# A change to a kernel

A Trainium2 kernel in Tile. Each change is traced through the code before it is run; then its result is given, and at the end why.

## The inputs

From the reference program:

~~~python
D_MODEL = 1024
BATCH = 1
SEQ = 1024
DEPTH = 2
N_MIXERS = 2
CONV_WIDTH = 3
HEAD_DIM = 64
N_Q_HEADS = D_MODEL // HEAD_DIM
N_KV_HEADS = 4
GROUP = N_Q_HEADS // N_KV_HEADS
WINDOW = 128
BLOCK = 128
D_FF = ((8 * D_MODEL // 3 + 255) // 256) * 256
QKV_WIDTH = (N_Q_HEADS + 2 * N_KV_HEADS) * HEAD_DIM
N_CONV_LAYERS = (DEPTH + 1) // 2
N_ATTN_LAYERS = DEPTH // 2
EPS = 1e-6
kernel_name = "hybrid_shortconv_swa_sink_alibi_swiglu"
_drawn_inputs = setup_inputs
def setup_inputs(seed: int = 0) -> dict:
    key = jax.random.key(seed)
    ks = jax.random.split(key, 14)
    f32 = jnp.float32
    d = D_MODEL
    def w(k, shape, fan_in):
        return jax.random.normal(k, shape, f32) * (fan_in ** -0.5)
    return {
        "x": jax.random.normal(ks[0], (BATCH, SEQ, d), f32),
        "conv_w_in": w(ks[1], (N_CONV_LAYERS, d, 3 * d), d),
        "conv_w": w(ks[2], (N_CONV_LAYERS, CONV_WIDTH, d), CONV_WIDTH),
        "conv_w_out": w(ks[3], (N_CONV_LAYERS, d, d), d),
        "attn_w_qkv": w(ks[4], (N_ATTN_LAYERS, d, QKV_WIDTH), d),
        "attn_q_gain": 1.0 + 0.05 * jax.random.normal(ks[5], (N_ATTN_LAYERS, HEAD_DIM), f32),
        "attn_k_gain": 1.0 + 0.05 * jax.random.normal(ks[6], (N_ATTN_LAYERS, HEAD_DIM), f32),
        "attn_sinks": 0.5 * jax.random.normal(ks[7], (N_ATTN_LAYERS, N_Q_HEADS), f32),
        "attn_w_o": w(ks[8], (N_ATTN_LAYERS, N_Q_HEADS * HEAD_DIM, d), N_Q_HEADS * HEAD_DIM),
        "norm_mixer": 1.0 + 0.05 * jax.random.normal(ks[9], (DEPTH, d), f32),
        "norm_ffn": 1.0 + 0.05 * jax.random.normal(ks[10], (DEPTH, d), f32),
        "ffn_w_gate_up": w(ks[11], (DEPTH, d, 2 * D_FF), d),
        "ffn_w_down": w(ks[12], (DEPTH, D_FF, d), D_FF),
    }
def setup_inputs(seed=0):
    import zlib
    import numpy as np
    out = dict(_drawn_inputs(seed))
    spreads = {}
    factors = {'attn_q_gain': 6.288, 'attn_k_gain': 6.275, 'attn_sinks': 200.0}
    for name, (base, spread) in spreads.items():
        noise = np.random.default_rng([zlib.crc32(name.encode()), seed]).standard_normal(out[name].shape)
        drawn = base * np.exp(spread * noise) if base else spread * noise
        out[name] = __import__('jax').numpy.asarray(drawn.astype(out[name].dtype))
    for name, factor in factors.items():
        out[name] = (out[name] * factor).astype(out[name].dtype)
    return out
~~~

## The kernel

This version passes the check below. Parts that the changes do not touch are left out, as marked.

~~~python
import heapq
from collections import deque
from contextlib import ExitStack
from types import SimpleNamespace
import concourse.bass as bass
import concourse.tile as tile
from concourse import mybir
from concourse._compat import with_exitstack
F32 = mybir.dt.float32
F32R = mybir.dt.float32r
AF = mybir.ActivationFunctionType
ALU = mybir.AluOpType
P = 128
D = 1024
T = 1024
NK = D // P
NB = T // P
HD = 64
NH = 16
DFF = 2816
NF = DFF // P
# ... lines 22 to 24 left out
NKV = 4
# ... lines 26 to 40 left out
GROUP = 4
# ... lines 42 to 48 left out
def trunk_kernel(ctx: ExitStack, tc: tile.TileContext, xT, small, table, w_in, w_out, w_kv, w_q, w_o, w_gu, w_dn, out):
    nc = tc.nc
    sb = ctx.enter_context(tc.tile_pool(name="sb", bufs=1))
# ... lines 52 to 55 left out
    def slot(tag, shape=(P, D), dtype=F32, bufs=1):
        uid[0] += 1
        return sb.tile(list(shape), dtype, tag=tag, name=f"{tag}_{uid[0]}", bufs=bufs)
# ... lines 59 to 61 left out
    def open_ends():
# ... lines 63 to 66 left out
        ends["pool"] = ends["stack"].enter_context(
            tc.tile_pool(name=f"pe{uid[0]}", bufs=1, space=bass.MemoryType.PSUM)
# ... lines 69 to 72 left out
    def bank(tag):
# ... lines 74 to 77 left out
        if tag in ("acc0", "acc1"):
            return ends["pool"].tile([P, 512], F32, tag=tag, name=f"{tag}_{uid[0]}", bufs=1)
        return pm.tile([P, 512], F32, tag=tag, name=f"{tag}_{uid[0]}", bufs=1)
    def plain(ap):
        return ap.bitcast(F32)
    class Weights:
        def __init__(self, tags=None):
            self.tags = tags
            self.raw = slot(tags[0]) if tags else slot("WR", bufs=2)
            self.hi = self.lo = None
        def alloc(self):
            if self.tags:
                self.hi, self.lo = (slot(t, dtype=F32R) for t in self.tags[1:])
                return
            self.hi = slot("WH", dtype=F32R, bufs=2)
            self.lo = slot("WL", dtype=F32R, bufs=2)
        def load(self, src, k0, n):
            c = slice(k0 * P, (k0 + n) * P)
            nc.sync.dma_start(self.raw[:, c].rearrange("p (k c) -> p k c", c=P), src)
        def load_pairs(self, src, k0, n):
            c = slice(k0 * P, (k0 + n) * P)
            p = slice(k0 // 2 * P, (k0 + n + 1) // 2 * P)
# ... lines 100 to 103 left out
        def split(self, k0, n, hi_eng, lo_eng):
            c = slice(k0 * P, (k0 + n) * P)
            if self.hi is None:
                self.alloc()
            if hi_eng is act:
                act.copy(self.hi[:, c], self.raw[:, c])
            else:
                hi_eng.tensor_copy(self.hi[:, c], self.raw[:, c])
            lo_eng.tensor_tensor(self.lo[:, c], self.raw[:, c], plain(self.hi)[:, c], ALU.subtract)
    def load_w(src, n, hi_eng=act, lo_eng=dve):
        w = Weights()
        w.load(src, 0, n)
        w.split(0, n, hi_eng, lo_eng)
        return w
    SPARE = ("P0", "P1")
    class Acc:
        def __init__(self, tags=("acc", "acc")):
            self.parts = [(bank(tags[h]), slice(h * 512, h * 512 + 512)) for h in range(len(tags))]
        def half(self, h):
            return self.parts[h][0]
    def product_step(ps, w, xs, k, first, last):
        wh = w.hi[:, k * P : (k + 1) * P]
        wl = w.lo[:, k * P : (k + 1) * P]
        for j in (0, 1):
            for h in (0, 1):
                c = slice(h * 512, h * 512 + 512)
                pe.matmul(ps.half(h), wh, xs[:, j, c], start=first and j == 0, stop=False)
            yield
        for h in (0, 1):
            c = slice(h * 512, h * 512 + 512)
# ... lines 134 to 139 left out
    def product_by_halves(ps, w, operands, n, chunk):
        i = 0
        for k0 in range(0, n, chunk):
            for h in (0, 1):
                c = slice(h * 512, h * 512 + 512)
                if k0 == 0:
                    ps.parts.append((bank("acc"), c))
                for k in range(k0, k0 + chunk):
                    kc = slice(k * P, (k + 1) * P)
                    for j, (wp, xp) in enumerate(((w.hi, 0), (w.hi, 1), (w.lo, 0))):
# ... lines 150 to 169 left out
    for tag in ("WR", "WH", "WL"):
        slot(tag, bufs=2)
# ... lines 172 to 181 left out
    def finish_x(stage, m, first, hi_eng=act, ss_eng=pool, parts=1):
# ... lines 183 to 187 left out
        cs = [slice(i * D // parts, (i + 1) * D // parts) for i in range(parts)]
        for c in cs:
            if hi_eng is act:
# ... lines 191 to 193 left out
        for c in cs:
            dve.scalar_tensor_tensor(xs[:, 1, c], X[m][:, c], g, plain(xs[:, 0, c]), ALU.mult, ALU.subtract)
# ... lines 196 to 198 left out
        else:
            sq = slot(("G2", "G11")[m % 2])
            act.activation(sq, X[m], AF.Square)
            ss_eng.tensor_tensor(state["ss"], state["ss"], sq, ALU.add)
    def rsqrt(y, m, shape):
        t = slot("rs_t", shape, bufs=2)
# ... lines 205 to 208 left out
        dve.tensor_scalar(t, t, -0.5, 1.5, ALU.mult, ALU.add)
        dve.tensor_tensor(y, y, t, ALU.mult)
    def token_r():
        r = slot("r", (P, NB))
        m = slot("rs_m", (P, NB))
        for h in range(2):
            c = slice(h * 4, h * 4 + 4)
# ... lines 216 to 219 left out
    def token_mean(h, m):
# ... lines 221 to 224 left out
        dve.tensor_scalar(m, ps[:, 0:4], 1.0 / D, EPS, ALU.mult, ALU.add)
    def token_r_rows():
        ss = state["ss"]
        one = slot("s0", (P, P), F32R)
        dve.memset(plain(one), 1.0)
        hi, lo = slot("G3", dtype=F32R), slot("G4", dtype=F32R)
        m, t, rb = slot("G2"), slot("G5"), slot("G0")
        for h in range(2):
            c = slice(h * 512, h * 512 + 512)
            act.copy(hi[:, c], ss[:, c])
            dve.tensor_tensor(lo[:, c], ss[:, c], plain(hi)[:, c], ALU.subtract)
            ps = bank(("P2", "P3")[h])
            pe.matmul(ps, one, hi[:, c], start=True, stop=False)
            pe.matmul(ps, one, lo[:, c], start=False, stop=True)
            dve.tensor_scalar(m[:, c], ps, 1.0 / D, EPS, ALU.mult, ALU.add)
# ... lines 240 to 243 left out
            dve.scalar_tensor_tensor(rb[:, c], t[:, c], 1.5, rb[:, c], ALU.add, ALU.mult)
        return rb
    def add_x(m, ps):
        for src, c in ps.parts:
            dve.tensor_tensor(X[m][:, c], src, X[m][:, c], ALU.add)
# ... lines 249 to 256 left out
    def conv_layer():
# ... lines 258 to 263 left out
        def load_parts(k, n):
            load_b(k, n)
            wx.load_pairs(w_in[2 * NK], k, n)
            wc.load_pairs(w_in[NK], k, n)
        def load_x(k, c=slice(0, D)):
# ... lines 269 to 271 left out
        dve.memset(plain(zero), 0.0)
# ... lines 273 to 275 left out
        load_x(0, slice(0, 512))
        load_b(0, 1)
        load_x(0, slice(512, D))
# ... lines 279 to 281 left out
        load_parts(1, 1)
        for k in range(NK):
            if 0 < k < NK - 1:
                load_x(k + 1)
                if k % 2:
                    load_parts(k + 1, 2)
            if k == 4:
                nc.sync.dma_start(cst[:, C_SINK:], small[:, C_SINK:])
            if k < 2 or k % 2 == 0:
                n = 1 if k < 2 else 2
                for w in (wb, wx, wc):
                    w.split(k, n, act, dve)
# ... lines 294 to 300 left out
        for k in range(0, NK, 2):
            wc1.split(k, 2, act, dve)
        line = Line()
        at = line.at
        line.end = -2 * 18 * MM
# ... lines 306 to 310 left out
        def mean():
# ... lines 312 to 316 left out
            dve.tensor_scalar(r["m"], ps[:, 0:NB], 1.0 / D, EPS, ALU.mult, ALU.add)
# ... lines 318 to 348 left out
        in_sums = [tc.dram_tile((4, P, 4 * P), F32, name=f"s0_{u}") for u in range(GROUP)]
        for u in range(GROUP):
            it = {}
            at(-30.0 + u, load_pair, it, f"A{2 + u}", *sources(u))
            at((-9.0, -5.5, 3.5, 6.0)[u], sums_in_place, it, 0, 4)
            at((-6.4, -2.9, 6.1, 8.6)[u], store_sums, it, in_sums[u])
        kept = {name: tc.dram_tile((P, T), F32, name=f"in_{name}") for name in ("b0", "x0", "c0", "c1")}
# ... lines 356 to 369 left out
        def t_sum(out_, a, b):
            dve.tensor_tensor(out_(), a(), b(), ALU.subtract)
        def part(p, odd, h):
            return lambda: X[2 * p + odd][:, halves[h]]
        def t2(p):
            def get():
                if p // 2 not in T2:
                    T2[p // 2] = slot("WL", (P, 2, HALF), bufs=2)
# ... lines 378 to 412 left out
        def taps(j, h, u_of, t):
# ... lines 414 to 419 left out
            def add(s):
                a = max(c.start, s)
                y = Y[j][:, a : c.stop]
                dve.scalar_tensor_tensor(y, u_of()[:, a - s : c.stop - s], w[2 - s], y, ALU.mult, ALU.add)
            at(t, first)
            at(t + 0.8, add, 1)
            at(t + 0.85, add, 2)
# ... lines 427 to 429 left out
        def unit_product(u, k, tag, direct):
# ... lines 431 to 450 left out
            def add(x):
                dve.tensor_tensor(x(), get(), x(), ALU.add)
            s3 = lambda: units[u, "s3"]
            flat = lambda: units[u, "sa"]
            def c22():
                dve.tensor_tensor(s3(), units[u, "b"], s3(), ALU.add)
            if k == 0:
                def f():
                    units[u, "sa"] = slot(sa_tags[u])
                    act.copy(sa(0), get())
                at(t + 0.05, f)
            if k == 1:
                at(t + 0.05, add, lambda: sa(0))
                if kind == "cc" and direct:
                    at(t + 0.8, gate, j, 0, lambda: sa(0))
            if k == 2:
                if direct:
                    at(t + 0.05, lambda: act.copy(sa(1), get()))
                else:
                    at(t + 0.05, add, lambda: sa(1))
            if k == 3 and direct:
                def f():
                    units[u, "s3"] = slot(f"s{u % 2}", (P, HALF))
                    act.copy(s3(), get())
# ... lines 475 to 478 left out
            if k == 3 and not direct:
                at(t + 0.05, add, s3)
                if kind == "bx":
                    at(t + 0.8, lambda: dve.tensor_tensor(sa(1), s3(), sa(1), ALU.mult))
            if k == 5 and not direct:
                def f():
                    if u in (2, 3):
                        units[u, "s3"] = X[2 * u - 2 - 2 * (u == 2)][:, lo_half]
                    else:
                        units[u, "s3"] = slot(f"s{u % 2}", (P, HALF))
                    act.copy(s3(), get())
                at(t + 0.05, f)
                at(t + 0.1, add, lambda: sa(1))
            if k == 6 and not direct:
                at(t + 0.05, lambda: act.copy(sa(1), get()))
            if k == 6 and direct:
                at(t + 0.05, add, lambda: sa(1))
# ... lines 496 to 518 left out
        def unit_weights(u, t):
            it = {}
            srcs = sources(u)
            def load1():
                units[u, "w1"] = slot("WR", (P, 2, 4 * P), bufs=2)
                nc.sync.dma_start(units[u, "w1"], srcs[0])
            def load2():
                units[u, "w2"] = slot("WH", (P, 2, 4 * P), bufs=2)
                nc.sync.dma_start(units[u, "w2"], srcs[1])
            def first():
                a, b = (slot("WL", (P, 2, 4 * P), bufs=2) for _ in range(2))
# ... lines 530 to 556 left out
        def back(name, tag, t):
            def load():
                R[name] = slot(tag)
                nc.sync.dma_start(R[name], kept[name])
            def mult(h):
                dve.tensor_tensor(R[name][:, halves[h]], R[name][:, halves[h]], rows[h], ALU.mult)
            at(t, load)
# ... lines 564 to 569 left out
        back("x0", "X0", t + 41.0)
# ... lines 571 to 578 left out
        def split_z(j, tag, h, t):
            it = {}
            def hi():
                if z[j] is None:
                    z[j] = pair_slot(tag)
                it["steps"] = split_steps(z[j][:, 0, halves[h]], z[j][:, 1, halves[h]], Y[j][:, halves[h]])
                it["steps"][0]()
            at(t, hi)
            at(t + 0.7, lambda: it["steps"][1]())
        def load_again(m, t):
            def load():
                X[m] = slot(f"X{m}")
                load_x(m)
            at(t, load)
# ... lines 593 to 618 left out
            line=line,
            lead_in=lead_in,
            slots=(
                ("XS0", "XS1"),
                ("XS2", "XS3"),
                ("XS4", "XS5"),
                ("A0", "A1"),
                ("XS6", "XS7"),
                ("A2", "A3"),
                ("A4", "A5"),
            ),
        )
        return line, mixer
    xres = [tc.dram_tile((P, T), F32, name=f"xres{m}") for m in range(NK)]
# ... lines 633 to 638 stand in the diff
        def __init__(self):
            self.end = 0.0
            self.parts = []
            self.heap = []
            self.n = 0
        def at(self, t, f, *args):
            self.n += 1
            heapq.heappush(self.heap, (t, self.n, f, args))
        def work(self, n, f, *args):
            self.parts.append((self.end, f, args))
            self.end += n * MM
        def until(self, t):
            while self.heap and self.heap[0][0] <= t + 1e-6:
                _, _, f, args = heapq.heappop(self.heap)
# ... lines 653 to 658 left out
    def sums_of(a11, a12, a21, a22, s2, s3, s1, s4):
        return [
            lambda: dve.tensor_tensor(s3, a11, a21, ALU.subtract),
            lambda: dve.tensor_tensor(s2, a22, s3, ALU.subtract),
            lambda: dve.tensor_tensor(s4, a12, s2, ALU.subtract),
            lambda: dve.tensor_tensor(s1, a21, a22, ALU.add),
        ]
    def weight_sums(dst, w1, w2, j0, n, raw_tag, sum_tag, line=None, t=0.0):
        c = slice(j0 * P, (j0 + n) * P)
        it = {}
        def load():
            raw = slot(raw_tag, (P, 2, 2, 2 * P), bufs=2 if raw_tag == "WL" else 1)[:, :, :, 0 : n * P]
            nc.sync.dma_start(raw[:, 0], w1[:, :, c])
            nc.sync.dma_start(raw[:, 1], w2[:, :, c])
# ... lines 673 to 678 stand in the diff
        def store():
            nc.gpsimd.dma_start(dst[:, :, c].rearrange("s p c -> p s c"), it["s"])
        if line is None:
            load()
            add()
# ... lines 684 to 691 stand in the diff
            nc.sync.dma_start(it["raw"][:, i], w)
    def sums_in_place(it, i=0, n=2):
        raw = it["raw"]
        a11, a12, a21, a22 = raw[:, 0, 0], raw[:, 0, 1], raw[:, 1, 0], raw[:, 1, 1]
        for o, a, b, op in (
            (a11, a11, a21, ALU.subtract),
            (a21, a21, a22, ALU.add),
            (a22, a22, a11, ALU.subtract),
            (a12, a12, a22, ALU.subtract),
        )[i : i + n]:
            dve.tensor_tensor(o, a, b, op)
    def store_sums(it, dst):
        nc.gpsimd.dma_start(dst.rearrange("s p c -> p s c"), it["raw"].rearrange("p w e c -> p (w e) c"))
    def split_steps(out_hi, out_lo, raw, lo_eng=dve):
        return (
            lambda: act.copy(out_hi, raw),
            lambda: lo_eng.tensor_tensor(out_lo, raw, plain(out_hi), ALU.subtract),
        )
    def scheme(line, ring_tags):
        at = line.at
        units = {}
        def rooms(tags):
            out_ = []
            for tag in tags:
                if tag in ("WH", "WL"):
                    out_.append(lambda tag=tag: (slot(tag, (P, 2, 4 * P), F32R, bufs=2), tag))
# ... lines 718 to 730 left out
        def load_raw(it, src, n):
            raw = slot(("WR", "WH")[raws["n"] % 2], (P, 4 * P), bufs=2)[:, 0 : n * P]
# ... lines 733 to 735 left out
        def split_granule(it, raw_of, n, room, t, lo_eng=dve):
            def hi():
                w, it["tag"] = room()
                it["w"] = w
                raw = raw_of()
                it["steps"] = split_steps(w[:, 0, 0 : n * P], w[:, 1, 0 : n * P], raw, lo_eng)
                it["steps"][0]()
            at(t, hi)
            at(t + 0.8, lambda: it["steps"][1]())
        def granule_work(it, n, ops_of, j, bank_of, start, stop, cut=1):
            for e in range(n):
                last = stop and e == n - 1
                def three(e=e, last=last):
# ... lines 749 to 751 left out
                    c = slice(e * P, (e + 1) * P)
                    parts = cut if last else 1
                    for i in range(parts):
                        q = slice(i * HALF // parts, (i + 1) * HALF // parts)
# ... lines 756 to 759 left out
        def ring_granule(n, ops_of, j, bank_of, start, stop, src=None, raw_of=None, room=None, split=True, lo_eng=dve, cut=1):
            it = {}
            t = line.end
            if src is not None:
                at(t - LEAD - 7.0, load_raw, it, src, n)
                raw_of = lambda: it["raw"]
            if split:
                split_granule(it, raw_of, n, room or ring_room, t - LEAD, lo_eng)
            granule_work(it, n, ops_of, j, bank_of, start, stop, cut)
            if split and room is None:
# ... lines 770 to 777 left out
        return SimpleNamespace(
# ... lines 779 to 788 left out
    def operands_of(line, slots):
        B = {k: [] for k in range(KINDS)}
        def put(k, p, src, t, lo_eng=dve):
            it = {}
            def hi():
                if not B[k]:
                    B[k] = [slot(tag, (P, 2, 2, HALF), F32R) for tag in slots[k]]
                o = B[k][p // 2][:, p % 2]
                it["steps"] = split_steps(o[:, 0, :], o[:, 1, :], src(), lo_eng)
                it["steps"][0]()
            line.at(t, hi)
            line.at(t + 0.9, lambda: it["steps"][1]())
        return B, put
    def channel_mixer(layer, next_stage, src_of, operands, raw_tags, extra_tags, slots, line, lead_in):
        at = line.at
        n_op = NK
        tail = n_op * 3 * MM
        unit = 12 * MM
        tools = scheme(line, [f"G{(3 + i) % RING}" for i in range(RING)])
        units, rooms, ring, ring_room = tools.units, tools.rooms, tools.ring, tools.ring_room
        load_raw, split_granule, granule_work = tools.load_raw, tools.split_granule, tools.granule_work
# ... lines 810 to 835 stand in the diff
            c = slice(h * HALF, h * HALF + HALF)
            if (h, m) not in tails:
                tag = ("P0", "P2", "P1")[m % 3] if layer and h == 0 else "acc"
                tails[h, m] = tail_weights(h, m, line.end), bank_at(("tail", h, m), "x", tag)
            w, get = tails[h, m]
            for k in ks:
                def three(k=k):
                    hi, lo = w()
                    xs = operands[k]
                    ps = get()
                    kc = slice(k * P, (k + 1) * P)
                    pe.matmul(ps, hi[:, kc], xs[:, 0, c], start=k == 0, stop=False, skip_group_check=True)
                    pe.matmul(ps, hi[:, kc], xs[:, 1, c], start=False, stop=False, skip_group_check=True)
                    pe.matmul(ps, lo[:, kc], xs[:, 0, c], start=False, stop=k == n_op - 1, skip_group_check=True)
                line.work(3, three)
        def tail_item(h, m, k0=0):
            c = slice(h * HALF, h * HALF + HALF)
            tail_part(h, m, range(k0, n_op))
            get = tails[h, m][1]
            t = line.end
            def square():
                if layer and h == 0 and m == 0:
                    units["sq"] = slot("A2", (P, 3, HALF))
                if m == 0:
                    state["ss", h] = units["sq"][:, 2] if layer and h == 0 else slot(f"s{h}", (P, HALF))
                    act.activation(state["ss", h], X[m][:, c], AF.Square)
                else:
                    if layer and h == 0:
# ... lines 864 to 867 left out
            at(t + 0.05, lambda: dve.tensor_tensor(X[m][:, c], get(), X[m][:, c], ALU.add))
            at(t + 0.8, square)
            at(t + 0.9, lambda: nc.gpsimd.dma_start(xres[m][:, c], X[m][:, c]))
            if m:
                at(t + 1.6, lambda: dve.tensor_tensor(state["ss", h], state["ss", h], units["sq", h, m], ALU.add))
        B, put = operands_of(line, slots)
        def half_chain(h, t):
# ... lines 875 to 880 left out
            def guess():
                v["m"] = slot("hr_m", (P, NB, 2), bufs=2)[:, 0:4, 0]
                v["r"] = slot("hr_t", (P, NB, 2), bufs=2)[:, 0:4, 0]
                dve.tensor_scalar(v["m"], v["ps"][:, 0:4], 1.0 / D, EPS, ALU.mult, ALU.add)
# ... lines 885 to 893 left out
        def scale(h, m):
            c = slice(h * HALF, h * HALF + HALF)
            g0 = C_GAIN + (1 if layer == 0 else 3) * NK
# ... lines 897 to 900 left out
        for m in range(NK):
            n = first_items.get((0, m), 0)
            begin1 += (n_op - n) * 3 * MM if n < n_op else 0.0
        origin = begin1 - 8 * tail
        begin2 = begin1 + 8 * tail
        for h in (0, 1):
            for m in range(NK):
                if first_items.get((h, m), 0) < n_op:
                    tail_item(h, m, first_items.get((h, m), 0))
        whole = len(raw_tags) == GROUP
        early = {(k, u): {} for k in range(3 if whole else 2) for u in range(GROUP)}
# ... lines 912 to 917 left out
        def load_first(u):
# ... lines 919 to 921 left out
            nc.sync.dma_start(pairs[u]["raw"][:, 0], w_gu[layer, u])
        for u in range(GROUP):
            if whole:
                t = (origin + 4.0, origin + 12.0, begin1 + 1.0, begin1 + 8.0)[u]
                at(t, load_pair, pairs[u], raw_tags[u], w_gu[layer, u], w_gu[layer, NF + u])
                ts = (t + 8.0, t + 10.0, t + 18.0)
                at(t + 12.0, sums_in_place, pairs[u], 0)
                at(t + (15.2 if u == 3 else 14.0), sums_in_place, pairs[u], 2)
                at(t + (16.7 if u == 3 else 15.5), store_sums, pairs[u], first_sums[layer][u])
# ... lines 931 to 933 left out
            for k in range(len(ts)):
                split_granule(early[k, u], lambda u=u, k=k: first_raw(u, k), 4, extra_rooms[u] if k == 2 else ring_room, ts[k])
# ... lines 936 to 950 left out
        def sum_t1(p):
            b11, b12, b21, b22 = t_lo(p)
            dve.tensor_tensor(b11, b12, b11, ALU.subtract)
        def sum_t2(p):
            if p % 2 == 0:
                T2[p // 2] = slot("WL", (P, 2, HALF), bufs=2)
            b11, b12, b21, b22 = t_lo(p)
            dve.tensor_tensor(T2[p // 2][:, p % 2], b22, b11, ALU.subtract)
        def sum_t3(p):
            b11, b12, b21, b22 = t_lo(p)
            dve.tensor_tensor(b12, b22, b12, ALU.subtract)
        def sum_t4(p):
            b11, b12, b21, b22 = t_lo(p)
            dve.tensor_tensor(b21, b21, T2[p // 2][:, p % 2], ALU.subtract)
# ... lines 965 to 989 left out
        def unit_product(u, k, tag, direct):
# ... lines 991 to 994 left out
            if u < GROUP:
                srcs = {0: w_gu[layer, u][:, 0], 1: w_gu[layer, u][:, 1], 4: w_gu[layer, NF + u][:, 1]}
                if (k, u) in early:
                    it = early[k, u]
# ... lines 999 to 1001 left out
                else:
                    src = srcs[k] if k in srcs else first_sums[layer][u][SUMS[k]]
# ... lines 1004 to 1016 left out
                def f():
                    units[u, "sa"] = slot(f"G{8 + u % 4}", (P, 2, HALF))
                    act.copy(sa(0), get())
                at(t + 0.05, f)
            if k == 1:
                at(t + 0.05, lambda: dve.tensor_tensor(sa(0), get(), sa(0), ALU.add))
# ... lines 1023 to 1025 left out
            def c22():
                dve.tensor_tensor(units[u, "s3"], units[u, "b"], units[u, "s3"], ALU.add)
            if k == 3:
                def f():
                    tag = f"s{u % 2}" if u not in (2, 3) else "X0" if u == 2 else "X2"
                    units[u, "s3"] = slot(tag, (P, HALF))
                    act.copy(units[u, "s3"], get())
# ... lines 1033 to 1037 left out
            if k == 4:
                def f():
                    H[u] = slot(("X4", "X6", "X1", "X3")[u % 4])
                    dve.tensor_tensor(H[u][:, lo_half], get(), sa(0), ALU.mult)
                def g():
                    nc.gpsimd.dma_start(hidden[layer][u // 4][u % 2, u // 2 % 2], H[u][:, lo_half])
                at(t + 0.05, f)
                at(t + 0.8, g)
            if k == 6:
                at(t + 0.05, lambda: dve.tensor_tensor(sa(1), get(), sa(1), ALU.add))
                at(t + 0.8, lambda: silu(sa(1)))
                at(t + 1.6, lambda: dve.tensor_tensor(H[u][:, hi_half], units[u, "s3"], sa(1), ALU.mult))
                if u % 2:
                    dst = hidden[layer][u // 4]
                    q = u // 2 % 2
                    tt = {}
                    def f():
                        tt["a"], tt["b"] = slot("X5", (P, 2, HALF)), slot("X7", (P, 2, HALF))
                        he = H[u - 1]
                        dve.tensor_tensor(tt["b"][:, 1], he[:, hi_half], he[:, lo_half], ALU.subtract)
                        dve.tensor_tensor(tt["a"][:, 0], H[u][:, hi_half], tt["b"][:, 1], ALU.subtract)
                    def g():
                        dve.tensor_tensor(tt["a"][:, 1], H[u][:, hi_half], H[u - 1][:, hi_half], ALU.subtract)
                        dve.tensor_tensor(tt["b"][:, 0], H[u][:, lo_half], tt["a"][:, 0], ALU.subtract)
# ... lines 1062 to 1075 left out
        def unit_weights(u, t):
            it = {}
            def load1():
                units[u, "w1"] = slot("WR", (P, 2, 4 * P), bufs=2)
                nc.sync.dma_start(units[u, "w1"], w_gu[layer, u])
            def load2():
                units[u, "w2"] = slot("WH", (P, 2, 4 * P), bufs=2)
                nc.sync.dma_start(units[u, "w2"], w_gu[layer, NF + u])
            def first():
                a, b = (slot("WL", (P, 2, 4 * P), bufs=2) for _ in range(2))
# ... lines 1086 to 1100 left out
        def next_operand(m, h, t):
            c = slice(h * HALF, h * HALF + HALF)
            def hi():
                g = cst[:, C_GAIN + next_stage * NK + m : C_GAIN + next_stage * NK + m + 1]
                if m not in xs:
                    xs[m] = pair_slot(f"XS{m}")
                act.activation(xs[m][:, 0, c], X[m][:, c], AF.Copy, scale=g)
            def lo():
                g = cst[:, C_GAIN + next_stage * NK + m : C_GAIN + next_stage * NK + m + 1]
                dve.scalar_tensor_tensor(xs[m][:, 1, c], X[m][:, c], g, plain(xs[m][:, 0, c]), ALU.mult, ALU.subtract)
            at(t, hi)
            at(t + 0.9, lo)
        def down_product(u, k, granules):
            m1, m2 = 2 * u, 2 * u + 1
            srcs = {0: w_dn[layer, m1][:, 0], 1: w_dn[layer, m1][:, 1], 4: w_dn[layer, m2][:, 1]}
            src = srcs[k] if k in srcs else down_sums[layer][u][SUMS[k]]
            name = {1: "d1", 5: "e", 6: "e"}.get(k, "d")
            get = bank_at(u, name, bank_tag(u, k))
            for g in granules:
                n = min(4, PAIRS - 4 * g)
                c = slice(4 * g * P, (4 * g + n) * P)
                last = 4 * g + n == PAIRS
                cut = 2 if next_stage is None and k == KINDS - 1 and u == GROUP - 1 else 1
# ... lines 1124 to 1128 left out
            c = slice(h * HALF, h * HALF + HALF)
            if cut > 1:
                for i, queue in enumerate((nc.sync, nc.scalar)):
                    q = slice(i * HALF // 2, (i + 1) * HALF // 2)
                    f = slice(c.start + q.start, c.start + q.stop)
                    at(t + 0.05, lambda q=q, f=f: dve.tensor_tensor(X[m][:, f], get()[:, q], X[m][:, f], ALU.add))
                    at(t + 0.05, lambda f=f, queue=queue: queue.dma_start(out[m * P : (m + 1) * P, f], X[m][:, f]))
                return
            at(t + 0.05, lambda: dve.tensor_tensor(X[m][:, c], get(), X[m][:, c], ALU.add))
            if k in (0, 2, 3):
                return
            if next_stage is not None:
                at(t + 0.9, lambda: nc.sync.dma_start(xmid[m][:, c], X[m][:, c]))
            if next_stage is None:
# ... lines 1143 to 1145 left out
            def square():
                sq = slot(f"s{h}", (P, HALF)) if first else slot("WL", (P, HALF), bufs=2)
# ... lines 1148 to 1153 left out
            if not first:
                at(t + 1.6, lambda: dve.tensor_tensor(state["ss", h], state["ss", h], units["sq", k, u], ALU.add))
# ... lines 1156 to 1158 left out
        steady_begins = line.end
        steady(GROUP, 0)
        steady(GROUP, 1)
        begin = line.end + 7 * (NF - GROUP) * unit - 2 * unit
        for u in range(GROUP, NF):
            more = u + 1 < NF
            unit_weights(u, line.end)
            for k in (2, 5, 3):
                steady(u, k)
            if more:
                steady(u + 1, 0)
            else:
                down_product(0, 0, [0])
            steady(u, 4)
            if more:
                steady(u, 6)
                steady(u + 1, 1)
# ... lines 1176 to 1187 stand in the diff
        staging = deque(["G10", "G11"])
        at(begin - 5 * unit, staging.append, "G8")
        at(begin + 8.5, staging.append, "G9")
        def load_hidden(k, i, t, t_split):
            n = min(2, PAIRS - 2 * i)
            it = {}
            def load():
                it["tag"] = staging.popleft()
                it["raw"] = slot(it["tag"], (P, 2, HALF))[:, 0:n]
                nc.sync.dma_start(it["raw"], hidden[layer][i][k, 0:n].rearrange("j p c -> p j c"))
            def hi():
                o = HB[k][i] = slot(slots2[k][i], (P, 2, 2, HALF), F32R)
                it["steps"] = split_steps(o[:, 0:n, 0, :], o[:, 0:n, 1, :], it["raw"])
                it["steps"][0]()
            def lo():
                it["steps"][1]()
                staging.append(it["tag"])
            at(t, load)
            at(t_split, hi)
            at(t_split + 1.2, lo)
        for i, d in enumerate((7.6, 7.0, 4.7, 4.2, 3.2, 1.6)):
            load_hidden(0, i, begin - d * unit, begin - (d - 2.2) * unit)
        for k in range(1, KINDS):
            s = begin + GROUP * down * k
            for i in range(SLOTS):
                load_hidden(k, i, s - 26.5 + 4.0 * i, s - 20.0 + 4.0 * i)
        def load_x(m):
            X[m] = slot(f"X{m}")
            nc.sync.dma_start(X[m], xres[m])
        for m, d in ((0, 1.0), (2, 1.5), (1, 2.0), (3, 2.5), (4, 17.0), (6, 20.0), (5, 22.0), (7, 22.5)):
            at(begin + d, load_x, m)
        for g in range(3):
            for u in range(0 if g else 2, GROUP):
                down_product(u, 0, [g])
        assert abs(line.end - begin - GROUP * down) < 1e-3
        for k in range(1, KINDS):
            if k == KINDS - 1 and next_stage is not None:
                t = line.end
                for i, (m, h) in enumerate([(m, 0) for m in range(NK)] + [(m, 1) for m in range(1, NK, 2)]):
                    next_operand(m, h, t + 0.5 + 2.0 * i)
            for u in range(GROUP):
                down_product(u, k, [0, 1, 2])
        if layer == 0:
            for i in range(2 * GROUP):
                u = i // 2
                weight_sums(
                    first_sums[1][u], w_gu[1, u], w_gu[1, NF + u], 2 * (i % 2), 2, "WL", "WL", line, begin + 20.0 + 12.0 * i
                )
        return SimpleNamespace(xs=xs, ring=ring, begin=begin)
    def attention_layer(line, mixer):
        at = line.at
        xs = mixer.xs
        end0 = line.end
        pt_tag, pv_tag = "acc2", "acc3"
        small_mm = 0.42
        small_turn = 0.42
        def prepare():
            act.preload_act_table_set("natural_log_exp_and_others")
            sinks = cst[:, C_SINK : C_SINK + NH]
            dve.tensor_scalar(sinks, sinks, -1.0, None, ALU.mult)
# ... lines 1248 to 1253 left out
        def token_r(h):
            c = slice(h * 4, h * 4 + 4)
# ... lines 1256 to 1263 left out
        raw = {}
# ... lines 1265 to 1267 left out
        def split_kv(k):
            src = raw["kv", k // 2][:, k % 2]
            if k < 6:
                room = slot(("WR", "WH", "WL")[k // 2], (P, 2, 2 * NKV * HD), F32R, bufs=2)
            else:
                if k == 6:
                    raw["a2"] = slot("A2", (P, 2, 2, 2 * NKV * HD), F32R)
                room = raw["a2"][:, k - 6]
            WKV[k] = room
            return split_steps(room[:, 0], room[:, 1], src)
# ... lines 1278 to 1280 left out
        def split_q(k):
            if k < 4:
                room = slot(("A3", "A0", "A1", "A4")[k], (P, 2, D), F32R)
                WQ[k] = room[:, 0], room[:, 1]
            else:
                WQ[k] = tuple(slot(f"X{2 * (k - 4) + i}", dtype=F32R) for i in (0, 1))
            return split_steps(WQ[k][0], WQ[k][1], raw["q", k])
        def split_at(t, f, k, d):
            it = {}
            def hi():
                it["s"] = f(k)
                it["s"][0]()
            at(t, hi)
# ... lines 1294 to 1296 left out
        for k, t in enumerate((-13.6, -12.4, -11.2, -10.0, 1.3, 2.7, -4.0, -3.2)):
            split_at(end0 + t, split_kv, k, 0.8)
        for k, t in enumerate((-14.5, -14.4, -11.9, -9.2, -7.2, -4.5, -1.8, 0.2)):
            at(end0 + t, load_q, k)
        for k, t in enumerate((-2.0, -0.9, 0.2, 1.9, 3.9, 5.2, 6.6, 8.2)):
            split_at(end0 + t, split_q, k, 1.2)
        room = {}
        def load_table():
            room["T"] = slot("A5", (P, NH, P))
            nc.sync.dma_start(room["T"], table.rearrange("p (h c) -> p h c", c=P))
        at(end0 + 0.3, load_table)
        kv_ps, q_ps = {}, {}
        def piece(ps_of, b, k, w):
            def three():
                ps = ps_of()
                x = xs[k]
                t = slice(b * P, (b + 1) * P)
                hi, lo = w()
                pe.matmul(ps, x[:, 0, t], hi, start=k == 0, stop=False)
                pe.matmul(ps, x[:, 0, t], lo, start=False, stop=False)
                pe.matmul(ps, x[:, 1, t], hi, start=False, stop=k == NK - 1)
# ... lines 1318 to 1328 left out
        def q_piece(m, k):
            c = slice((m % 2) * HALF, (m % 2 + 1) * HALF)
            piece(get_bank(q_ps, m, q_tag(m)), m // 2, k, lambda: (WQ[k][0][:, c], WQ[k][1][:, c]))
        def mean_rows(d, b, n):
            d["m"] = slot("at_m", (P, 8), bufs=2)[:, 0:n]
            pool.tensor_scalar(d["m"], d["ss"], 1.0 / HD, tok["eps"][:, b : b + 1], ALU.mult, ALU.add)
        def guess_rows(d, b, n):
            d["y"] = slot("at_y", (P, 8), bufs=2)[:, 0:n]
            act.activation(d["y"], d["ss"], AF.Ln, scale=1.0 / HD, bias=tok["eps"][:, b : b + 1])
            act.activation(d["y"], d["y"], AF.Exp, scale=-0.5)
        def newton_rows(d, n):
            t = slot("at_t", (P, 8), bufs=2)[:, 0:n]
            pool.tensor_tensor(t, d["y"], d["y"], ALU.mult)
            pool.tensor_tensor(t, t, d["m"], ALU.mult)
            pool.tensor_scalar(t, t, -0.5, 1.5, ALU.mult, ALU.add)
            pool.tensor_tensor(d["y"], d["y"], t, ALU.mult)
        KV = {}
        def side_room(i):
            if "side" not in room:
                room["side"] = slot("G11", (P, 2, QUAD * P))
            return room["side"][:, i]
# ... lines 1350 to 1353 left out
        def dv_room(b):
            if ("dv", b % 2) not in room:
                room["dv", b % 2] = slot(("G10", "G3")[b % 2], (P, 2, NKV, 2, HD), F32R)
            return room["dv", b % 2]
        def v_room(b):
            if "v" not in room:
                room["v"] = [slot(f"G{8 + i}", (P, 2, NKV, 2, HD), F32R) for i in (0, 1)]
            return room["v"][b % 4 // 2][:, b % 2]
# ... lines 1362 to 1369 left out
        def kv_v_lo(b):
            v = v_room(b + 1)
            dve.scalar_tensor_tensor(
                v[:, :, 1, :], kv_heads(b, 1), tok["r"][:, b : b + 1], plain(v[:, :, 0, :]), ALU.mult, ALU.subtract
            )
        def kv_sum(b):
            KV[b]["ss"] = slot("at_s", (P, 8), bufs=2)[:, 0:NKV]
            dve.tensor_reduce(KV[b]["ss"], KV[b]["sq"], mybir.AxisListType.X, ALU.add)
# ... lines 1378 to 1386 left out
        def key_rooms(c):
            if "kz" not in room:
                room["kz"] = [slot(f"G{6 + i}", (P, 2, 2, 2, P), F32R) for i in (0, 1)]
            return room["kz"][c]
# ... lines 1391 to 1394 left out
        def key_hi(b, c, g):
            rows = slice(g * HD, (g + 1) * HD)
            act.activation(key_rooms(c)[rows, g, 0, b % 2, :], KT[b, c][rows, 0:P], AF.Copy, scale=state["qkg"][rows])
        def key_lo(b, c, g):
            rows = slice(g * HD, (g + 1) * HD)
            kz = key_rooms(c)
            dve.scalar_tensor_tensor(
# ... lines 1402 to 1404 left out
                plain(kz)[rows, g, 0, b % 2, :],
                ALU.mult,
                ALU.subtract,
            )
        def key_twice(b, c, g):
            rows, rest = slice(g * HD, (g + 1) * HD), slice((1 - g) * HD, (2 - g) * HD)
            kz = key_rooms(c)
            nc.sync.dma_start(plain(kz)[rest, g, :, b % 2, :], plain(kz)[rows, g, :, b % 2, :])
        def dv_sum(b, i):
            d, v, w = scratch(), plain(v_room(b + 1)), plain(v_room(b))
            if i == 0:
                pool.tensor_tensor(d, v[:, :, 0, :], w[:, :, 0, :], ALU.subtract)
            elif i == 1:
                pool.tensor_tensor(d, d, v[:, :, 1, :], ALU.add)
            else:
                pool.tensor_tensor(d, d, w[:, :, 1, :], ALU.subtract)
        def v_down(b, n=HD):
            nc.sync.dma_start(plain(v_room(b))[0:n], plain(v_room(b + 1))[0:n])
# ... lines 1423 to 1426 left out
        def dv_lo(b):
            d = dv_room(b)
            dve.scalar_tensor_tensor(
                d[0:HD, 0, :, 1, :], scratch()[0:HD], -1.0, plain(d)[0:HD, 0, :, 0, :], ALU.mult, ALU.subtract
            )
            pool.tensor_tensor(d[HD:P, 1, :, 1, :], scratch()[HD:P], plain(d)[HD:P, 1, :, 0, :], ALU.subtract)
        def dv_twice(b):
            d = plain(dv_room(b))
# ... lines 1435 to 1442 left out
        def q_sum(m):
            QC[m]["ss"] = slot("at_s", (P, 8), bufs=2)
            dve.tensor_reduce(QC[m]["ss"], QC[m]["x"], mybir.AxisListType.X, ALU.add)
# ... lines 1446 to 1459 left out
        def q_hi(m, e):
            if e == 0:
                Q[m] = slot(f"G{4 + m % 2}", (P, 2, QUAD * P), F32R)
            rows = slice(e * HD, (e + 1) * HD)
            act.copy(Q[m][rows, e], QC[m]["ps"][rows])
        def q_lo(m, e):
            rows, rest = slice(e * HD, (e + 1) * HD), slice((1 - e) * HD, (2 - e) * HD)
            dve.tensor_tensor(Q[m][rest, e], QC[m]["ps"][rows], plain(Q[m])[rows, e], ALU.subtract)
# ... lines 1468 to 1472 left out
        def e_room(u):
            if "E" not in room:
                room["E"] = slot("G2", (P, D + 16))[:, 0 : 2 * QUAD * (P + 1)].rearrange(
                    "p (i h c) -> p i h c", i=2, h=QUAD
                )
            return room["E"][:, u % 2]
        def scores(u):
# ... lines 1480 to 1483 left out
            twin = ends["pool"].tile([P, 2, 512], F32, tag="twin", name=f"twin_{u}", bufs=1)
# ... lines 1485 to 1501 left out
        def bias(u):
# ... lines 1503 to 1505 left out
            dve.tensor_tensor(e_room(u)[:, :, 0:P], o if b == 0 else p, room["T"][:, h : h + QUAD, :], ALU.add)
# ... lines 1507 to 1513 left out
        def least(u):
            S[u]["mx"] = slot("at_x", (P, QUAD), bufs=2)
            dve.tensor_reduce(S[u]["mx"], e_room(u), mybir.AxisListType.X, ALU.min)
        def exponents(u):
            den = S[u]["den"] = slot("at_d", (P, QUAD), bufs=2)
# ... lines 1519 to 1533 left out
        def turn_rooms():
            if "PT" not in room:
                room["PT"] = slot("G0", (P, 2, QUAD * P), F32R), slot("G1", (P, 2, 2, QUAD, HD), F32R)
            return room["PT"]
# ... lines 1538 to 1541 left out
        def turn_lo(u):
            t = turn_rooms()[0]
            dve.tensor_tensor(t[:, 1], S[u]["pt"], plain(t[:, 0]), ALU.subtract)
# ... lines 1545 to 1549 left out
        def under(u):
            o = plain(turn_rooms()[1])
# ... lines 1552 to 1571 left out
        def o_room(n):
            if n % 2 == 0:
                if "o" not in room:
                    room["o"] = slot("s1", (P, QUAD * P))
                return room["o"]
# ... lines 1577 to 1582 left out
        def o_add(u):
            o = o_rows(u)
            dve.tensor_tensor(o, S[u]["pv"][HD:P, :], o, ALU.add)
# ... lines 1586 to 1592 left out
        def o_lo(n, part=range(QUAD)):
            for i in part:
                pool.tensor_tensor(o_at(n, i, 1), o_room(n)[:, i * P : (i + 1) * P], plain(o_at(n, i, 0)), ALU.subtract)
        def lead_in(tail_part, tail_item):
# ... lines 1597 to 1625 left out
            def turn_keys(b, c, t_hi, t_lo):
                line.work(small_turn, key_turn, b, c)
                t_hi = line.end + 0.05 if t_hi is None else t_hi
                t_lo = line.end + 0.5 if t_lo is None else t_lo
# ... lines 1630 to 1780 left out
        channel_mixer(
            1,
            None,
            lambda m: w_o[m],
# ... lines 1785 to 1848 left out
        "w_o": _tiles(inp["attn_w_o"][0][o_rows]),
        "w_gu": np.stack([_pair_tiles(w) for w in inp["ffn_w_gate_up"]]),
        "w_dn": np.stack([_pair_tiles(w) for w in inp["ffn_w_down"]]),
# ... lines 1852 to 1868 left out
~~~

## The check

Each version is built for the chip and then run in the instruction-level simulator with its race detector on. The run must end, and the outputs must be finite and agree with the reference within bounds. A version can fail by a data race, a semaphore race, a deadlock, NaN or inf, wrong values, a read of memory that it has not written, or a refusal by the build. The simulator fills memory that was never written with NaN and refuses most reads of bytes that still belong to an earlier tile. Tile gives a tile its slot at its first write; tiles of one tag take their slots in the order in which the code first writes them, while other ready work may be reordered; a deadlock over slots is found when the kernel is built.

## Change 1, to the kernel above

~~~diff
--- before.py
+++ after.py
@@ -633,6 +633,7 @@
     xmid = [tc.dram_tile((P, T), F32, name=f"xmid{m}") for m in range(NK)]
     first_sums = [[tc.dram_tile((4, P, 4 * P), F32, name=f"s1_{l}_{u}") for u in range(GROUP)] for l in range(2)]
     down_sums = [[tc.dram_tile((4, P, PAIRS * P), F32, name=f"s2_{l}_{u}") for u in range(GROUP)] for l in range(2)]
+    wo_parts = [tc.dram_tile((2, P, NK * P), F32, name=f"wo{m}") for m in range(NK)]
     hidden = [[tc.dram_tile((KINDS, 2, P, HALF), F32, name=f"h_{l}_{i}") for i in range(SLOTS)] for l in range(2)]
     lo_half, hi_half = slice(0, HALF), slice(HALF, T)
     class Line:
@@ -673,6 +674,10 @@
             it["raw"] = raw
         def add():
             raw = it["raw"]
+            if sum_tag is None:
+                sums_in_place(it, 0, 4)
+                it["s"] = raw.rearrange("p w e c -> p (w e) c")
+                return
             s = it["s"] = slot(sum_tag, (P, 4, 2 * P), bufs=2 if sum_tag == "WL" else 1)[:, :, 0 : n * P]
             for f in sums_of(raw[:, 0, 0], raw[:, 0, 1], raw[:, 1, 0], raw[:, 1, 1], s[:, 3], s[:, 0], s[:, 2], s[:, 1]):
                 f()
@@ -684,8 +689,8 @@
             store()
         else:
             line.at(t, load)
-            line.at(t + 7.0, add)
-            line.at(t + 9.5, store)
+            line.at(t + (7.0 if sum_tag else 5.5), add)
+            line.at(t + (9.5 if sum_tag else 7.5), store)
     def load_pair(it, tag, w1, w2):
         it["raw"] = slot(tag, (P, 2, 2, 4 * P))
         for i, w in enumerate((w1, w2)):
@@ -810,26 +815,25 @@
         ring_granule, bank_at = tools.ring_granule, tools.bank_at
         def tail_weights(h, m, t):
             it = {}
-            c = slice(0, n_op * P)
-            early = layer == 1 and h == 0 and 0 < m < 5
             def load():
                 it["w"] = Weights()
                 it["w"].load(src_of(m), 0, n_op)
             def hi():
+                c = slice(0, n_op * P)
                 it["w"].alloc()
                 it["steps"] = split_steps(it["w"].hi[:, c], it["w"].lo[:, c], it["w"].raw[:, c])
                 it["steps"][0]()
-            def lo(i):
-                h = slice(i * n_op * P // 4, (i + 1) * n_op * P // 4)
-                w = it["w"]
-                pool.tensor_tensor(w.lo[:, h], w.raw[:, h], plain(w.hi)[:, h], ALU.subtract)
-            at(t - (17.0 if early else 14.0), load)
-            at(t - (8.2 if early else 5.2), hi)
-            if early:
-                for i in range(4):
-                    at(t - (5.0 if m < 4 else 4.0) + 1.3 * i, lo, i)
+            def load_parts():
+                tag = ("WR", "WH", "WL")[(NK * h + m) % 3]
+                it["w"] = SimpleNamespace(hi=slot(tag, dtype=F32R, bufs=2), lo=slot(tag, dtype=F32R, bufs=2))
+                for e, room in enumerate((it["w"].hi, it["w"].lo)):
+                    nc.sync.dma_start(plain(room), wo_parts[m][e])
+            if layer == 1:
+                at(t - 13.0, load_parts)
             else:
-                at(t - (2.6 if layer == 1 and h == 0 and m == 5 else 4.2), lambda: it["steps"][1]())
+                at(t - 14.0, load)
+                at(t - 5.2, hi)
+                at(t - 4.2, lambda: it["steps"][1]())
             return lambda: (it["w"].hi, it["w"].lo)
         tails = {}
         def tail_part(h, m, ks):
@@ -1176,12 +1180,30 @@
             else:
                 down_product(1, 0, [0])
                 steady(u, 6)
+        def split_ahead(m, j, t):
+            c = slice(4 * j * P, 4 * (j + 1) * P)
+            it = {}
+            def load():
+                it["w"] = slot("X2", (P, 2, 4 * P), F32R)
+                raw = plain(it["w"])[:, 1]
+                nc.sync.dma_start(raw.rearrange("p (k c) -> p k c", c=P), w_o[m][:, 4 * j : 4 * j + 4])
+            def split():
+                w = it["w"]
+                for f in split_steps(w[:, 0], w[:, 1], plain(w)[:, 1], pool):
+                    f()
+                nc.gpsimd.dma_start(wo_parts[m][:, :, c].rearrange("e p c -> p e c"), plain(w))
+            at(t, load)
+            at(t + 5.0, split)
         pieces = [(m, j, min(2, PAIRS - j)) for j in range(0, PAIRS, 2) for m in range(GROUP)]
         step = (begin - 14.0 - steady_begins - 12.0) / len(pieces)
         for i, (m, j, n) in enumerate(pieces):
             weight_sums(
-                down_sums[layer][m], w_dn[layer, 2 * m], w_dn[layer, 2 * m + 1], j, n, "X0", "X2", line, steady_begins + 12.0 + step * i
+                down_sums[layer][m], w_dn[layer, 2 * m], w_dn[layer, 2 * m + 1], j, n, "X0", "X2" if layer else None, line,
+                steady_begins + 12.0 + step * i,
             )
+        if layer == 0:
+            for i in range(2 * NK):
+                split_ahead(i // 2, i % 2, steady_begins + 16.0 + 1.5 * step * i)
         order = ((0, 1, 2), (5, 3, 4), (6, 0, 1), (2, 4, 5), (3, 6, 0), (1, 2, 4), (5, 3, 6))
         slots2 = [[tag for k in ks for tag in slots[k]] for ks in order]
         down = 3 * PAIRS * MM
~~~

### Trace

1. The hunks, in order.
 - H1: `wo_parts`, eight DRAM tiles (2, 128, 1024) F32.
 - H2: `weight_sums.add` gains a `sum_tag is None` path, in place in the raw tile.
 - H3: its add and store move to t+5.5 and t+7.5 on that path.
 - H4: `tail_weights`, layer 1: load, split and the `early` pool splits go. `load_parts` fills two slots of one tag among WR, WH and WL from `wo_parts`. Layer 0 keeps -14.0, -5.2 and -4.2.
 - H5: `split_ahead` on tag X2, with SP load, ACT copy, GpSimd subtract and GpSimd store.
 - H6: the down sums take `None` in layer 0, and 16 `split_ahead` calls are queued there.

2. H1. `tc.dram_tile((2, P, NK * P), F32, ...)` has the form of `first_sums`. `wo_parts[m][e]` is [128, 1024], the shape of `slot(tag)` at (P, D). No SBUF is added: X2, WR, WH and WL already have 4096-byte slots, and X2's new tile is 2·512·4 = 4096 bytes.

3. H2 values. Does the in-place order put the sums where the stored layout wants them? The old call passes s2=`s[:, 3]`, s3=`s[:, 0]`, s1=`s[:, 2]`, s4=`s[:, 1]`. In place, a11 becomes a11-a21 = s3, a21 becomes a21+a22 = s1, a22 becomes a22-s3 = s2, and a12 becomes a12-s2 = s4. Flattened by (w e), a11 is 0, a12 is 1, a21 is 2, a22 is 3. That is s3, s4, s1, s2, as before. The second step reads a22 before it is overwritten, and the first reads the old a21. With `i=0, n=4` all four run.

4. H2 shapes. The raw tile is sliced to `0 : n * P`. Strides of w and e are 512 and 256 elements, so (w e) merges to a step of 256 with count 4 even when n = 1 cuts c to 128. The store's destination `s p c -> p s c` is [128, 4, n·128], the same shape. `sums_in_place(it, 0, 4)` reads `it["raw"]`, which `load` set, and it is defined in the enclosing function before any call.

5. H3 timing. X0 (bufs 1) is now held until the store finishes. With DFF = 2816 there are 22 units and 11 pairs, so 6·4 = 24 pieces. The span is about 7·18 units of 12 matmuls; at roughly 0.227 µs each that is about 342 µs, and `step` is about 13.2. Store at t+7.5 precedes the next load at about t+13.2. The last store is near begin-19, before `load_x(0)` at begin+1. No tile is overtaken here.

6. H5 operands. `raw = plain(it["w"])[:, 1]` is [128, 512], viewed as [128, 4, 128]; the source `w_o[m][:, 4*j : 4*j + 4]` is [128, 4, 128], the layout that `load(src_of(m), 0, n_op)` used with eight. `w_o` is a parameter of the enclosing kernel. `act.copy(w[:, 0], raw)` writes hi as F32R. Then pool computes `w[:, 1] = plain(w)[:, 1] - plain(w[:, 0])`.

7. Is that subtract harmful in place? Output and first input are the same elements in the same order, so each is read before it is replaced. All operands are SBUF; the Trainium skill's PSUM page bars GpSimd only from PSUM. Core k works on the same 16 partitions for both. The ACT producer and the later DMA are tile dependencies that Tile orders.

8. X2 ownership. In layer 0, X2 no longer carries sums. Loads fall at about steady_begins+16+19.8·i, splits 5 later. For i=0 the previous X2 holder is `units[3, "s3"]`, whose last use is the k=6 product of u=3 at t+1.6, in the part before `steady(GROUP, 0)` as far as is printed. For i=7 (m=3, j=1) the load is at about +155 and the preceding store was issued about 15 µs earlier. For i=15 the load is near begin-29 and the split near begin-24; `load_x(2)` comes at begin+1.5. Each tile is written, read and freed in code order.

9. Coverage of `wo_parts`. i//2 runs 0..7 and i%2 is 0 or 1; c is 0:512 then 512:1024. Both e planes are written by one store of [128, 2, 512]. So every byte is written in layer 0, and the readers exist only for `layer == 1`, later on the line. Tile tracks these tiles as it does `first_sums`, so SP's read waits for GpSimd's store. The DMA page warns that queue placement does not order such pairs; the semaphore does, and Tile supplies it.

10. H4 values. `plain(room)` receives the stored bits of hi and lo, and the matmuls read the same tiles as F32R, `kc` slices unchanged. The bits were already rounded by ACT and by the F32R output on pool. `key_twice` copies F32R bits through `plain` in the same manner. The return `(it["w"].hi, it["w"].lo)` fits the namespace. Both halves h read the same DRAM tiles.

11. H4 slots. Tags are (8h+m)%3. For h=0: WR, WH, WL, WR, WH, WL, WR, WH; for h=1: WL, WR, WH, WL, WR, WH, WL, WR. The rotation is unbroken across h. A tail is 24 matmuls, about 5.4 µs, so where tails run back to back m+3's load is issued at t_m+16.3-13 = t_m+3.3, inside tail m's matmuls. Does this deadlock? The load of m+3 waits for tail m's reads; tail m waits for its own loads and operands, not for that load. The release depends on all accessors, including ones traced later; tail m's reads do not wait for the load of m+3, so it is a delay and not a cycle.

12. Other holders of those tags. `split_kv` puts k=0..5 into both slots of WR, WH and WL, all read by the kv pieces of every block. The old tail also needed WR, WH and WL slots, so kv had to be finished for it too. T2 takes WL in `sum_t2`, which needs the X of both halves and so follows the last tails. `load_raw` takes WR and WH LEAD+7 before a granule, later than tail (1, 7)'s load at t-13 unless LEAD is large, and is freed by its split.

13. Remaining question: could a long-lived tile hold one slot of WH or WL across the tails? `rooms` accepts `"WH", "WL"`, and `extra_rooms[u]` is split at t+18. The old tail could live with one slot held; the new one needs both. Layer 1's `extra_tags` and the lead-in that opens the tails are left out, so this cannot be decided. Nothing printed shows such a holder.

14. Weighing. Values, shapes, coverage and engine rules close. The riskiest new access is the pair of slots in `load_parts`; it closes on the rotation `(NK * h + m) % 3` with release after tail m's matmuls. The leftover risk is a slot deadlock through a left-out holder. The forecast is a pass.

Verdict before the run: it passes the check (chance of passing: 75 in 100).

### Result

The version passed the check. It also gave the right result on a Trainium2 chip.

## Why change 1 passed

A near version deadlocked:

~~~text
DeadlockException: Deadlock detected!
Tile WL_1059_7097 (needed by I-7098, InstTensorTensor from kernel.py::662) is waiting for a slot of tag 'WL' of pool 'sb' (bufs=2); all of that tag's slots are held by WL_1048_7038, WL_1058_7095.
Tile WR_1065_7131 (needed by I-7132, InstDMACopy from kernel.py::735) is waiting for a slot of tag 'WR' of pool 'sb' (bufs=2); all of that tag's slots are held by WR_1050_7048, WR_1057_7086.
If the tiles on a line above must be live at the same time, raise bufs= for their tag or give some of them another tag.
  line 1883, in kernel: with tile.TileContext(nc) as tc:
~~~

From that version to this one (the hunks that bear on the fault; one other is left out):

~~~diff
--- before.py
+++ after.py
@@ -675,4 +675,8 @@
         def add():
             raw = it["raw"]
+            if sum_tag is None:
+                sums_in_place(it, 0, 4)
+                it["s"] = raw.rearrange("p w e c -> p (w e) c")
+                return
             s = it["s"] = slot(sum_tag, (P, 4, 2 * P), bufs=2 if sum_tag == "WL" else 1)[:, :, 0 : n * P]
             for f in sums_of(raw[:, 0, 0], raw[:, 0, 1], raw[:, 1, 0], raw[:, 1, 1], s[:, 3], s[:, 0], s[:, 2], s[:, 1]):
@@ -1177,10 +1181,28 @@
                 down_product(1, 0, [0])
                 steady(u, 6)
+        def split_ahead(m, j, t):
+            c = slice(4 * j * P, 4 * (j + 1) * P)
+            it = {}
+            def load():
+                it["w"] = slot("X2", (P, 2, 4 * P), F32R)
+                raw = plain(it["w"])[:, 1]
+                nc.sync.dma_start(raw.rearrange("p (k c) -> p k c", c=P), w_o[m][:, 4 * j : 4 * j + 4])
+            def split():
+                w = it["w"]
+                for f in split_steps(w[:, 0], w[:, 1], plain(w)[:, 1], pool):
+                    f()
+                nc.gpsimd.dma_start(wo_parts[m][:, :, c].rearrange("e p c -> p e c"), plain(w))
+            at(t, load)
+            at(t + 5.0, split)
         pieces = [(m, j, min(2, PAIRS - j)) for j in range(0, PAIRS, 2) for m in range(GROUP)]
         step = (begin - 14.0 - steady_begins - 12.0) / len(pieces)
         for i, (m, j, n) in enumerate(pieces):
             weight_sums(
-                down_sums[layer][m], w_dn[layer, 2 * m], w_dn[layer, 2 * m + 1], j, n, "X0", "X2", line, steady_begins + 12.0 + step * i
+                down_sums[layer][m], w_dn[layer, 2 * m], w_dn[layer, 2 * m + 1], j, n, "X0", "X2" if layer else None, line,
+                steady_begins + 12.0 + step * i,
             )
+        if layer == 0:
+            for i in range(2 * NK):
+                split_ahead(i // 2, i % 2, steady_begins + 16.0 + 1.5 * step * i)
         order = ((0, 1, 2), (5, 3, 4), (6, 0, 1), (2, 4, 5), (3, 6, 0), (1, 2, 4), (5, 3, 6))
         slots2 = [[tag for k in ks for tag in slots[k]] for ks in order]
@@ -1228,23 +1250,5 @@
             for u in range(GROUP):
                 down_product(u, k, [0, 1, 2])
-        def split_ahead(m, j, t):
-            c = slice(4 * j * P, 4 * (j + 1) * P)
-            it = {}
-            def load():
-                it["raw"] = slot("WL", (P, 4 * P), bufs=2)
-                nc.sync.dma_start(it["raw"].rearrange("p (k c) -> p k c", c=P), w_o[m][:, 4 * j : 4 * j + 4])
-            def hi():
-                it["w"] = slot("WL", (P, 2, 4 * P), F32R, bufs=2)
-                it["steps"] = split_steps(it["w"][:, 0], it["w"][:, 1], it["raw"], pool)
-                it["steps"][0]()
-            def store():
-                nc.gpsimd.dma_start(wo_parts[m][:, :, c].rearrange("e p c -> p e c"), plain(it["w"]))
-            at(t, load)
-            at(t + 5.0, hi)
-            at(t + 5.8, lambda: it["steps"][1]())
-            at(t + 7.3, store)
         if layer == 0:
-            for i in range(2 * NK):
-                split_ahead(i // 2, i % 2, begin + 111.0 + 6.0 * i)
             for i in range(2 * GROUP):
                 u = i // 2
~~~

The easiest place to break was where the sixteen w_o pieces of `split_ahead` find SBUF while other users rotate through their tag.

The near version put two tiles per piece, `it["raw"]` and `it["w"]`, on `"WL"` (bufs=2), queued at `begin + 111.0 + 6.0 * i`. `weight_sums` for `first_sums[1]` also takes two WL tiles per piece, `"WL", "WL"`, every 12.0 from `begin + 20.0`; its last piece loads raw at begin+104 and asks for its sum tile at begin+111, the time of the first `split_ahead` load, which the code queues earlier. A piece that holds one slot and needs a second can be stopped by another piece's tile. The message fits: `WL_1059_7097`, needed by an `InstTensorTensor`, waits while `WL_1048_7038` and `WL_1058_7095` hold both slots; a WR tile waits as well. The message does not name the owners, but `kernel.py::662` counts to the first subtraction of `sums_of`, which fits the last sums piece's `s`, kept out by its own raw and by the first `split_ahead` raw, whose split asks for its WL tile only after `s`.

Here a piece needs one tile: `slot("X2", (P, 2, 4 * P), F32R)`, with raw loaded into plane 1 and overwritten by lo. X2 is free of sums in layer 0 because `"X2" if layer else None` sends them in place into X0. No `split_ahead` piece then holds one slot while asking for another of the same tag, and the `first_sums[1]` pieces, which still take two WL tiles each, no longer share WL with it.

The rule comes from the message: tiles of one tag that must live together cannot exceed its bufs. The result is right in the simulator and, by its own run, on the chip.

The trace in hindsight. Step 8 decided it: X2 loads, splits and stores follow one another in code order with one tile per piece. Step 2 gave its 4096 bytes, step 7 its in-place subtract.

Step 12's list of WL holders is incomplete: it leaves out the `"WL", "WL"` sums of `first_sums[1]`, queued in layer 0 from `begin + 20.0` at 12.0 apart, the last at begin+104. These were the near version's rivals. Its `sum_t2` and `LEAD` remarks and step 13 rest on left-out lines.

Step 8's "last use is the k=6 product of u=3" also leans on left-out lines. The result settles step 13's doubt: no deadlock was found at the build.

To carry over. When a change adds staged work on a tag with few bufs, count the tiles each piece holds at once and list every other user queued in the same stretch; a piece that needs a single tile cannot wait on that tag while holding one of its slots.
